# Two-layer transformer trunk with pooling, memory attention and differential attention

A Trainium2 kernel in Tile, and a series of changes to it. Each change is traced through the code, then its result is given.

The kernel streams all weights from HBM through `Feed`, which loads raw tiles, splits each 512-column piece into a rounded `hi` part and a residual `lo` part, and hands out blocks in the order of use. Weight matmuls form the hi·hi, hi·lo and lo·hi products in PSUM, whose eight banks are divided among the tags "mm", "st", "t", "s" and "o". Work that would stall the TensorEngine, such as norm statistics and attention stages, is deferred with `at(d, fn)` and issued by `tick()`, which runs after every fourth weight block or once per wide step. Layer 0 mixes by windowed pooling and memory attention, layer 1 by differential and memory attention, and each ends in a squared-ReLU feed-forward part that adds into `resid`. Data dependencies follow the order in which the code issues reads and writes, and a tile's slot returns once its last accessor is done.

## The inputs

The reference program's inputs, by name, type and shape:

~~~text
x: float32 [1, 256, 2048]
mem: float32 [1, 256, 2048]
mix_norm: float32 [2, 2048]
w_in: float32 [2, 2048, 2048]
w_out: float32 [2, 2048, 2048]
mem_norm: float32 [2, 2048]
w_mem_kv: float32 [2, 2048, 1024]
mem_q_norm: float32 [2, 128]
mem_k_norm: float32 [2, 128]
ffn_norm: float32 [2, 2048]
w_ff1: float32 [2, 2048, 8192]
w_ff2: float32 [2, 8192, 2048]
pool_w: float32 [1, 4, 384, 384]
pool_scale: float32 [1, 1536]
kv_norm: float32 [2048]
w_kv: float32 [2048, 3072]
k_norm: float32 [64]
q_norm: float32 [1, 64]
diff_lambda: float32 [1, 4, 64]
subln_norm: float32 [1, 128]
~~~

## The kernel

This version passes the check below.

~~~python
import math
from contextlib import ExitStack
import numpy as np
import concourse.bass as bass
import concourse.tile as tile
from concourse import mybir
from concourse._compat import with_exitstack
F32 = mybir.dt.float32
F32R = mybir.dt.float32r
BF16 = mybir.dt.bfloat16
AF = mybir.ActivationFunctionType
ALU = mybir.AluOpType
AX = mybir.AxisListType
PSUM = bass.MemoryType.PSUM
P = 128
T = 256
NK = 16
HEADS = 12
EPS = 1e-6
LAM_INIT = 0.8 - 0.6 * math.exp(-0.3)
NH = 725
NBLK = 5796
CN = 0.5 ** (1.0 / 3.0)
LNC = math.log(CN)
G_MIX, G_MEM, G_FFN, G_KV = 0, 32, 64, 96
G_PS, G_MQ, G_MK, G_QN, G_KN, G_SUB = 112, 124, 126, 128, 130, 132
NPAR = 133
C_ID, C_MASK, C_COS, C_SIN, C_INV = 0, 128, 256, 512, 768
NCST = 784
NLAM = 256
WIN = (2, 4, 8, 16)
class Feed:
    AHEAD = 4
    def __init__(self, nc, wst, wpool):
        self.nc, self.wst, self.wpool = nc, wst, wpool
        self.order = []
        self.pos = 0
        self.loaded = 0
        self.raw = {}
        self.split = {}
        self.done = 0
    def load(self, upto):
        while self.loaded < min(upto, NH):
            h = self.loaded
            n = min(1024, (NBLK - 8 * h) * P)
            t = self.wpool.tile([P, 1024], F32, tag="raw", bufs=3, name=f"raw{h}")
            step = 512 if h == 0 else 1024
            for c in range(0, n, step):
                m = min(step, n - c)
                self.nc.sync.dma_start(t[:, c : c + m], self.wst[h, :, c : c + m])
            self.raw[h] = t
            self.loaded += 1
    def fill(self, q):
        nq = NBLK // 4
        while self.done < min(q + 1 + self.AHEAD, nq):
            i = self.done
            self.load(i // 2 + 3)
            src = self.raw[i // 2][:, (i % 2) * 512 : (i % 2) * 512 + 512]
            hi = self.wpool.tile([P, 512], F32R, tag="hi", bufs=5, name=f"hi{i}")
            lo = self.wpool.tile([P, 512], F32R, tag="lo", bufs=5, name=f"lo{i}")
            self.nc.scalar.copy(hi, src)
            self.nc.vector.tensor_sub(lo, src, hi.bitcast(F32))
            self.split[i] = (hi, lo)
            if i % 2:
                del self.raw[i // 2]
            self.done += 1
    def block(self, what):
        q, j = divmod(self.pos, 4)
        self.fill(q)
        self.order.append(what)
        self.pos += 1
        hi, lo = self.split[q]
        s = slice(j * P, j * P + P)
        if j == 3:
            del self.split[q]
        return hi[:, s], lo[:, s]
    def wide(self, what):
        q, j = divmod(self.pos, 4)
        assert j == 0
        self.fill(q)
        self.order.append(what)
        self.pos += 4
        return self.split.pop(q)
@with_exitstack
def trunk(ctx: ExitStack, tc: tile.TileContext, xT, memT, par, lam, cst, wst, yT):
    nc = tc.nc
    cp = ctx.enter_context(tc.tile_pool(name="cp", bufs=1))
    sp = ctx.enter_context(tc.tile_pool(name="sp", bufs=1))
    wp = ctx.enter_context(tc.tile_pool(name="wp", bufs=1))
    tp = ctx.enter_context(tc.tile_pool(name="tp", bufs=1))
    pp = ctx.enter_context(tc.tile_pool(name="pp", bufs=1, space=PSUM))
    nc.scalar.preload_act_table_set("natural_log_exp_and_others")
    feed = Feed(nc, wst, wp)
    pend = {}
    now = [0]
    def at(d, fn):
        pend.setdefault(now[0] + d, []).append(fn)
    def tick():
        now[0] += 1
        for fn in pend.pop(now[0], []):
            fn()
    def flush():
        while pend:
            tick()
    def vt(name, bufs=9):
        return tp.tile([P, T], F32, tag="v", bufs=bufs, name=name)
    def mmt(name):
        return pp.tile([P, 512], F32, tag="mm", bufs=3, name=name)
    def stt(out, a, s, b, op0, op1, **kw):
        nc.vector.scalar_tensor_tensor(out=out, in0=a, scalar=s, in1=b, op0=op0, op1=op1, **kw)
    param = cp.tile([P, NPAR], F32, name="param")
    const = cp.tile([P, NCST], F32, name="const")
    lamt = cp.tile([P, NLAM], F32, name="lamt")
    memraw = sp.tile([P, NK, T], F32, tag="S1", name="memraw")
    resid = cp.tile([P, NK, T], F32, name="resid")
    nc.sync.dma_start(param, par)
    def load_mem(k, n):
        nc.sync.dma_start(memraw[:, k : k + n, :], memT[:, k : k + n, :])
    def load_x(k, n):
        nc.sync.dma_start(resid[:, k : k + n, :], xT[:, k : k + n, :])
    load_mem(0, 1)
    feed.load(1)
    load_mem(1, 2)
    feed.load(2)
    load_mem(3, 2)
    feed.load(3)
    nc.gpsimd.dma_start(const, cst)
    nc.gpsimd.dma_start(lamt, lam)
    ident = const[:, C_ID : C_ID + P]
    ones_d = cp.tile([P, P], F32, name="ones_d")
    ones_h = cp.tile([P, P], F32, name="ones_h")
    ones_b = cp.tile([P, P], F32, name="ones_b")
    eps = cp.tile([P, 1], F32, name="eps")
    lnc = cp.tile([P, 1], F32, name="lnc")
    nc.vector.memset(ones_d, 1.0 / 2048)
    nc.vector.memset(eps, EPS)
    nc.vector.memset(lnc, LNC)
    nc.gpsimd.memset(ones_h, 1.0 / 128)
    nc.gpsimd.memset(ones_b, 0.0)
    nc.gpsimd.memset(ones_b[0:64, 0:64], 1.0 / 64)
    nc.gpsimd.memset(ones_b[64:128, 64:128], 1.0 / 64)
    def gcol(c):
        return param[:, c : c + 1]
    def rsqrt(out, mean):
        l = vt("rs_l")
        nc.scalar.activation(l, mean, AF.Ln, bias=eps)
        h = vt("rs_h")
        nc.scalar.activation(h, l, AF.Exp, bias=lnc, scale=-0.5)
        t = vt("rs_t")
        nc.scalar.activation(t, h, AF.Square)
        t2 = vt("rs_t2")
        stt(t2, mean, EPS, t, ALU.add, ALU.mult)
        stt(out, t2, 3.0 * CN * CN, h, ALU.subtract, ALU.mult, reverse0=True)
    def rsqrt_cols(out, v):
        n = v.shape[-1]
        w = [tp.tile([P, 8], F32, tag="w8", bufs=8, name="rc")[:, :n] for _ in range(4)]
        nc.scalar.activation(w[0], v, AF.Ln)
        nc.scalar.activation(w[1], w[0], AF.Exp, bias=lnc, scale=-0.5)
        nc.vector.tensor_mul(w[2], w[1], w[1])
        nc.vector.tensor_mul(w[3], w[2], v)
        stt(out, w[3], 3.0 * CN * CN, w[1], ALU.subtract, ALU.mult, reverse0=True)
    def stat(name):
        return pp.tile([P, T], F32, tag="st", bufs=1, name=name)
    def split_gain(dst, src, g):
        nc.scalar.activation(dst[:, 0:T], src, AF.Copy, scale=g)
        stt(dst[:, T : 2 * T], src, g, dst[:, 0:T].bitcast(F32), ALU.mult, ALU.subtract)
    def split_plain(dst, src):
        nc.scalar.copy(dst[:, 0:T], src)
        nc.vector.tensor_sub(dst[:, T : 2 * T], src, dst[:, 0:T].bitcast(F32))
    def a_part(ps, w, l, n, ks, xs, first=True, last=True):
        for i, k in enumerate(ks):
            hi, lo = feed.block((w, l, k, n, 1))
            nc.tensor.matmul(ps, hi, xs[:, k, :], start=first and i == 0, stop=False)
            nc.tensor.matmul(
                ps[:, T : 2 * T], lo, xs[:, k, 0:T], start=False, stop=last and i == len(ks) - 1
            )
            if feed.pos % 4 == 0:
                tick()
    def c_tile(ps, w, l, n, ks, xs):
        for i, k in enumerate(ks):
            hi, lo = feed.block((w, l, k, n, 1))
            nc.tensor.matmul(ps[:, 0:T], hi, xs[:, k, 0:T], start=i == 0, stop=False)
            nc.tensor.matmul(ps[:, 0:T], hi, xs[:, k, T : 2 * T], start=False, stop=False)
            nc.tensor.matmul(ps[:, 0:T], lo, xs[:, k, 0:T], start=False, stop=i == len(ks) - 1)
            if feed.pos % 4 == 0:
                tick()
    def wide_step(ps, what, xs, k):
        hi, lo = feed.wide(what)
        for t in range(2):
            xh = xs[:, k, t * P : t * P + P]
            xl = xs[:, k, T + t * P : T + t * P + P]
            nc.tensor.matmul(ps[t], xl, hi, start=k == 0, stop=False)
            nc.tensor.matmul(ps[t], xh, hi, start=False, stop=False)
            nc.tensor.matmul(ps[t], xh, lo, start=False, stop=k == NK - 1)
        tick()
    def b_tile(ps, w, l, c, xs):
        for k in range(NK):
            wide_step(ps, (w, l, k, c, 4), xs, k)
    def rstd_from(name):
        st = stat("st_" + name)
        nc.tensor.matmul(st, ones_d, acc[name], start=True, stop=True)
        r = cp.tile([P, T], F32, tag="r_" + name, name="r_" + name)
        rsqrt(r, st)
        return r
    def columns(name, bc):
        t = pp.tile([P, 512], F32, tag="t", bufs=1, name="tc_" + name)
        for i in range(2):
            nc.tensor.transpose(t[:, i * P : i * P + P], bc[:, i * P : i * P + P], ident)
        col = cp.tile([P, 2], F32, tag="c_" + name, name="c_" + name)
        nc.vector.tensor_copy(col, t.rearrange("p (a b) -> p a b", b=P)[:, 0:2, 0])
        col2 = cp.tile([P, 2], F32, tag="d_" + name, name="d_" + name)
        nc.vector.tensor_mul(col2, col, col)
        return col, col2
    def mem_norm(src, r, gain, dst, lag=2):
        nc.vector.tensor_mul(dst, src, r)
        sq = vt("mn_sq")
        nc.scalar.activation(sq, dst, AF.Square)
        def stats():
            st = stat("st_mn")
            nc.tensor.matmul(st, ones_h, sq, start=True, stop=True)
            y = vt("mn_y")
            rsqrt(y, st)
            stt(dst, dst, gain, y, ALU.mult, ALU.mult)
        at(lag, stats)
    def mem_head(src, gq, cols, k, v, e, pT, out):
        q = tp.tile([P, T], F32, tag="q", bufs=2, name="mq")
        sq = vt("mq_sq")
        nc.scalar.activation(q, src, AF.Copy, scale=gq)
        nc.scalar.activation(sq, src, AF.Square)
        y = tp.tile([P, 2], F32, tag="m2", bufs=12, name="mq_y")
        def stats():
            st = stat("st_mq")
            for t in range(2):
                nc.tensor.matmul(
                    st[:, 2 * t : 2 * t + 2], sq[:, t * P : t * P + P], ones_h[:, 0:2],
                    start=True, stop=True,
                )
            v2 = tp.tile([P, 2], F32, tag="m2", bufs=12, name="mq_v")
            nc.vector.tensor_mul(v2, st[:, 0:4].rearrange("p (a b) -> p a b", b=2)[:, :, 0], cols[1])
            nc.vector.tensor_scalar_add(v2, v2, EPS)
            rsqrt_cols(y, v2)
            nc.vector.tensor_mul(y, y, cols[0])
        def scores():
            s = pp.tile([P, 2, T], F32, tag="s", bufs=2, name="ms")
            for t in range(2):
                nc.tensor.matmul(s[:, t, :], q[:, t * P : t * P + P], k, start=True, stop=True)
            m = tp.tile([P, 2], F32, tag="m2", bufs=12, name="mm_max")
            nc.vector.tensor_reduce(out=m, in_=s, axis=AX.X, op=ALU.max, negate=True)
            nc.vector.tensor_mul(m, m, y)
            z = tp.tile([P, 2], F32, tag="m2", bufs=12, name="mm_sum")
            for t in range(2):
                nc.scalar.activation(
                    e[:, t, :], s[:, t, :], AF.Exp, bias=m[:, t : t + 1], scale=y[:, t : t + 1],
                    accum_out=z[:, t : t + 1],
                )
            zr = tp.tile([P, 2], F32, tag="m2", bufs=12, name="mm_rec")
            nc.vector.reciprocal(zr, z)
            for t in range(2):
                nc.vector.tensor_scalar_mul(e[:, t, :], e[:, t, :], zr[:, t : t + 1])
        def turn():
            t4 = pp.tile([P, 2, T], F32, tag="t", bufs=1, name="mt")
            for mb in range(2):
                for t in range(2):
                    nc.tensor.transpose(
                        t4[:, mb, t * P : t * P + P], e[:, t, mb * P : mb * P + P], ident
                    )
            nc.scalar.copy(pT, t4)
        def pv():
            o = pp.tile([P, T], F32, tag="o", bufs=1, name="mo")
            for mb in range(2):
                nc.tensor.matmul(o, v(mb), pT[:, mb, :], start=mb == 0, stop=mb == 1)
            nc.scalar.copy(out[:, 0:T], o)
            nc.vector.tensor_sub(out[:, T : 2 * T], o, out[:, 0:T].bitcast(F32))
        at(1, stats)
        at(2, scores)
        at(5, turn)
        at(6, pv)
    def mem_gain(l):
        g = cp.tile([P, 1], F32, tag=f"mqg{l}", name=f"mqg{l}")
        nc.vector.tensor_scalar_mul(g, gcol(G_MQ + l), 128.0 ** -0.5)
        return g
    acc = {}
    def add_square(key, src, first, act=False):
        if first:
            acc[key] = tp.tile([P, T], F32, tag="acc", bufs=2, name="acc")
            nc.gpsimd.tensor_mul(acc[key], src, src)
            return
        sq = tp.tile([P, T], F32, tag="psq", bufs=3, name="psq")
        if act:
            nc.scalar.activation(sq, src, AF.Square)
        else:
            nc.gpsimd.tensor_mul(sq, src, src)
        nc.gpsimd.tensor_add(acc[key], acc[key], sq)
    def resid_add(ps, n):
        nc.vector.tensor_add(resid[:, n, :], resid[:, n, :], ps[:, 0:T])
        nc.vector.tensor_add(resid[:, n, :], resid[:, n, :], ps[:, T : 2 * T])
    def resid_done(n, splits):
        for dst, g in splits:
            split_gain(dst[:, n, :], resid[:, n, :], gcol(g + n))
        add_square("x", resid[:, n, :], n == 0)
    def ffn(l, xs, sz, last):
        zs = {}
        r = [None]
        def up(q):
            z = sp.tile([P, NK, 512], F32R, tag=sz[q % 2], name=f"z{l}_{q}")
            zs[q] = z
            for i in range(NK):
                ps = mmt("ff1")
                a_part(ps, "w_ff1", l, q * NK + i, range(NK), xs)
                if r[0] is None:
                    r[0] = rstd_from("x")
                c = vt("ff_c")
                nc.scalar.copy(c, ps[:, T : 2 * T])
                y = vt("ff_y")
                nc.vector.tensor_add(y, ps[:, 0:T], c)
                stt(y, y, 0.0, r[0], ALU.max, ALU.mult)
                z2 = vt("ff_z2")
                nc.scalar.activation(z2, y, AF.Square)
                nc.scalar.copy(z[:, i, 0:T], z2)
                nc.vector.tensor_sub(z[:, i, T : 2 * T], z2, z[:, i, 0:T].bitcast(F32))
        def down(q, done):
            z = zs.pop(q)
            for n in range(NK):
                ps = mmt("ff2")
                for i in range(NK):
                    hi, lo = feed.block(("w_ff2", l, q * NK + i, n, 1))
                    nc.tensor.matmul(ps, hi, z[:, i, :], start=i == 0, stop=False)
                    nc.tensor.matmul(
                        ps[:, T : 2 * T], lo, z[:, i, 0:T], start=False, stop=i == NK - 1
                    )
                    if feed.pos % 4 == 0:
                        tick()
                resid_add(ps, n)
                if done:
                    done(n)
        up(0)
        up(1)
        down(0, None)
        up(2)
        down(1, None)
        up(3)
        down(2, None)
        return lambda done: down(3, done)
    big = sp.tile([P, 6144], F32, tag="big", name="big0")
    ups = [big[:, i * 816 : i * 816 + 816].rearrange("p (c t) -> p c t", c=3) for i in range(2)]
    sbs = [
        big[:, 1632 + i * 816 : 1632 + i * 816 + 816].rearrange("p (c t) -> p c t", c=3)
        for i in range(2)
    ]
    mk = big[:, 3264:4288].rearrange("p (h t) -> p h t", h=4)
    ebuf = [
        big[:, 4288 + i * 512 : 4800 + i * 512].rearrange("p (a t) -> p a t", a=2) for i in range(2)
    ]
    pTb = big[:, 5312:5824].rearrange("p (a t) -> p a t", a=2)
    for u in ups:
        nc.vector.memset(u[:, :, 0:16], 0.0)
    mv = cp.tile([P, 2, 512], F32, name="mv")
    mems = sp.tile([P, NK, 512], F32R, tag="S0", name="mems0")
    xs = sp.tile([P, NK, 512], F32R, tag="S2", name="xs0")
    def mem_chunk(k):
        split_gain(mems[:, k, :], memraw[:, k, :], gcol(G_MEM + k))
        add_square("mem", memraw[:, k, :], k == 0)
    def x_chunk(k):
        split_gain(xs[:, k, :], resid[:, k, :], gcol(G_MIX + k))
        add_square("x", resid[:, k, :], k == 0, act=True)
    mem_chunk(0)
    kps = [mmt("mk0") for _ in range(3)] + [pp.tile([P, 512], F32, tag="o", bufs=1, name="mk0")]
    vps = [pp.tile([P, 512], F32, tag="s", bufs=2, name="mv0") for _ in range(2)]
    for k in range(NK):
        if k + 1 < NK:
            mem_chunk(k + 1)
        if k % 2 == 0 and k + 5 < NK:
            load_mem(k + 5, min(2, NK - k - 5))
        if k % 2 == 0:
            load_x(k, 2)
        if k >= 4:
            x_chunk(k - 4)
        for n in range(4):
            hi, lo = feed.block(("w_mem_kv", 0, k, n, 1))
            ps = kps[n][:, 0:T]
            nc.tensor.matmul(ps, hi, mems[:, k, 0:T], start=k == 0, stop=False)
            nc.tensor.matmul(ps, hi, mems[:, k, T : 2 * T], start=False, stop=False)
            nc.tensor.matmul(ps, lo, mems[:, k, 0:T], start=False, stop=k == NK - 1)
        tick()
        wide_step(vps, ("w_mem_kv", 0, k, 1, 4), mems, k)
    for k in range(12, NK):
        x_chunk(k)
    mem_r = rstd_from("mem")
    mem_c = columns("mem", mem_r)
    for n in range(4):
        mem_norm(kps[n][:, 0:T], mem_r, gcol(G_MK + 0), mk[:, n, :], 2 + n)
    for t in range(2):
        nc.scalar.activation(mv[:, t, :], vps[t], AF.Copy, scale=mem_c[0][:, t : t + 1])
    cat = sp.tile([P, NK, 512], F32R, tag="S0", name="cat0")
    mqg0 = mem_gain(0)
    r_x = c_x = None
    for h in range(4):
        ps = mmt("mq0")
        c_tile(ps, "w_in", 0, 12 + h, range(NK), xs)
        if h == 0:
            r_x = rstd_from("x")
            c_x = columns("x", r_x)
        mem_head(
            ps[:, 0:T], mqg0, c_x, mk[:, h, :], lambda mb, h=h: mv[:, mb, h * P : h * P + P],
            ebuf[h % 2], pTb, cat[:, 12 + h, :],
        )
    pooled = sp.tile([P, 12, 512], F32R, tag="S1", name="pooled")
    def group_u(g):
        up = ups[g % 2]
        for c in range(3):
            ps = mmt("u")
            c_tile(ps, "w_in", 0, 3 * g + c, range(NK), xs)
            nc.vector.tensor_mul(up[:, c, 16:], ps[:, 0:T], r_x)
        w = WIN[g]
        cur = up
        for s in range(g + 1):
            d = 1 << s
            lo = 2 * d - 1
            nxt = sbs[s % 2]
            nc.vector.tensor_add(nxt[:, :, lo:], cur[:, :, lo:], cur[:, :, lo - d : 272 - d])
            cur = nxt
        res = sbs[(g + 1) % 2][:, :, 16:]
        stt(res, cur[:, :, 16:], 1.0 / w, up[:, :, 16:], ALU.mult, ALU.subtract)
        inv = const[:, C_INV : C_INV + w].unsqueeze(1).to_broadcast([P, 3, w])
        nc.vector.tensor_mul(res[:, :, 0:w], cur[:, :, 16 : 16 + w], inv)
        nc.vector.tensor_sub(res[:, :, 0:w], res[:, :, 0:w], up[:, :, 16 : 16 + w])
        for c in range(3):
            split_plain(pooled[:, 3 * g + c, :], res[:, c, :])
    def group_w(g, tag="mm"):
        for n in range(3):
            ps = pp.tile([P, 512], F32, tag=tag, bufs=2 if tag == "s" else 3, name="pw")
            for i in range(3):
                hi, lo = feed.block(("pool_w", g, i, n, 1))
                x_i = pooled[:, 3 * g + i, :]
                nc.tensor.matmul(ps[:, 0:T], hi, x_i[:, 0:T], start=i == 0, stop=False)
                nc.tensor.matmul(ps[:, 0:T], hi, x_i[:, T : 2 * T], start=False, stop=False)
                nc.tensor.matmul(ps[:, 0:T], lo, x_i[:, 0:T], start=False, stop=i == 2)
                if feed.pos % 4 == 0:
                    tick()
            split_gain(cat[:, 3 * g + n, :], ps[:, 0:T], gcol(G_PS + 3 * g + n))
    def out_tiles(l, cat, ks, lead, fx, between):
        first = [mmt("wo") for _ in range(3)]
        for n in range(3):
            a_part(first[n], "w_out", l, n, ks[:lead], cat, last=False)
        between()
        for n in range(NK):
            if n < 3:
                ps = first[n]
                a_part(ps, "w_out", l, n, ks[lead:], cat, first=False)
            else:
                ps = mmt("wo")
                a_part(ps, "w_out", l, n, ks, cat)
            resid_add(ps, n)
            resid_done(n, [(fx, G_FFN + 16 * l)])
    group_u(3)
    group_u(2)
    group_w(3)
    group_u(1)
    group_w(2)
    group_u(0)
    group_w(1)
    def last_group():
        group_w(0, "s")
        flush()
    fx = sp.tile([P, NK, 512], F32R, tag="S2", name="fx0")
    order0 = [9, 10, 11, 6, 7, 8, 3, 4, 5, 12, 13, 14, 15, 0, 1, 2]
    out_tiles(0, cat, order0, 13, fx, last_group)
    down = ffn(0, fx, ("S1", "S0"), False)
    x_kv = sp.tile([P, NK, 512], F32R, tag="S2", name="x_kv")
    x_mx = sp.tile([P, NK, 512], F32R, tag="S1", name="x_mx")
    down(lambda n: resid_done(n, [(x_kv, G_KV), (x_mx, G_MIX + 16)]))
    kv = sp.tile([P, 6144], F32, tag="big", name="big1")
    kT = kv[:, 0:3072].rearrange("p (c t) -> p c t", c=12)
    vv = kv[:, 3072:6144].rearrange("p (a d) -> p a d", a=2)
    def rope_tables(g, scale):
        tabs = []
        for i, c in enumerate((C_COS, C_SIN)):
            t = cp.tile([P, T], F32, tag=f"rope{i}", name=f"rope{i}")
            nc.vector.tensor_scalar(
                out=t, in0=const[:, c : c + T], scalar1=gcol(g + i), scalar2=scale,
                op0=ALU.mult, op1=ALU.mult,
            )
            tabs.append(t)
        return tabs
    swap = [i + 8 for i in range(8)] + list(range(8)) + list(range(16, 32))
    def k_norm(src, r, tabs, dst, lag=2):
        raw = tp.tile([P, T], F32, tag="raw2", bufs=3, name="qk_raw")
        nc.vector.tensor_mul(raw, src, r)
        sq = vt("qk_sq")
        nc.scalar.activation(sq, raw, AF.Square)
        sh = vt("qk_sh")
        nc.vector.stream_shuffle(sh, raw, swap)
        t1 = vt("qk_t1")
        nc.gpsimd.tensor_mul(t1, raw, tabs[0])
        nc.vector.tensor_mul(sh, sh, tabs[1])
        t3 = vt("qk_t3")
        nc.vector.tensor_add(t3, t1, sh)
        def stats():
            st = stat("st_qk")
            nc.tensor.matmul(st, ones_b, sq, start=True, stop=True)
            y = vt("qk_y")
            rsqrt(y, st)
            nc.vector.tensor_mul(dst, t3, y)
        at(lag, stats)
    mems1 = sp.tile([P, NK, 512], F32R, tag="S0", name="mems1")
    def mem_again(p):
        t = wp.tile([P, 4, T], F32, tag="raw", bufs=3, name="memraw1")
        nc.sync.dma_start(t, memT[:, 4 * p : 4 * p + 4, :])
        for k in range(4):
            at(
                6 + 2 * k,
                lambda k=k: split_gain(mems1[:, 4 * p + k, :], t[:, k, :], gcol(G_MEM + 16 + 4 * p + k)),
            )
    for p in range(4):
        at(46 + 9 * p, lambda p=p: mem_again(p))
    r1 = None
    ktab = rope_tables(G_KN, 1.0)
    for n in range(12):
        ps = mmt("k1")
        c_tile(ps, "w_kv", 0, n, range(NK), x_kv)
        if r1 is None:
            r1 = rstd_from("x")
            c1 = columns("x", r1)
        k_norm(ps[:, 0:T], r1, ktab, kT[:, n, :])
    for c in range(3):
        ps = [mmt("v1a"), mmt("v1b")]
        b_tile(ps, "w_kv", 0, 3 + c, x_kv)
        for t in range(2):
            nc.scalar.activation(
                vv[:, t, 512 * c : 512 * c + 512], ps[t], AF.Copy, scale=c1[0][:, t : t + 1]
            )
    att = sp.tile([P, 8192], F32, tag="S2", name="att")
    mk1 = att[:, 0:1024].rearrange("p (h t) -> p h t", h=4)
    mqg1 = mem_gain(1)
    for n in range(4):
        ps = mmt("mk1")
        c_tile(ps, "w_mem_kv", 1, n, range(NK), mems1)
        mem_norm(ps[:, 0:T], mem_r, gcol(G_MK + 1), mk1[:, n, :])
    ps = [mmt("mv1a"), mmt("mv1b")]
    b_tile(ps, "w_mem_kv", 1, 1, mems1)
    mv1 = att[:, 1024:2048].rearrange("p (a d) -> p a d", a=2)
    for t in range(2):
        nc.scalar.activation(mv1[:, t, :], ps[t], AF.Copy, scale=mem_c[0][:, t : t + 1])
    e1b = [att[:, 2048 + i * 512 : 2560 + i * 512].rearrange("p (m t) -> p m t", m=2) for i in range(2)]
    e0b = [att[:, 3072 + i * 256 : 3328 + i * 256].rearrange("p (m t) -> p m t", m=2) for i in range(2)]
    ab = [att[:, 3584 + i * 384 : 3968 + i * 384] for i in range(2)]
    aTb = [att[:, 4352 + i * 384 : 4736 + i * 384] for i in range(2)]
    pT1 = att[:, 5120:5632].rearrange("p (a t) -> p a t", a=2)
    qb = [att[:, 5632 + i * 256 : 5888 + i * 256] for i in range(6)]
    em1 = [att[:, 7168 + i * 512 : 7680 + i * 512].rearrange("p (a t) -> p a t", a=2) for i in range(2)]
    lp = lamt.rearrange("p (a d) -> p a d", a=4)
    ld = tp.tile([P, 2], F32, tag="m2", bufs=12, name="ld")
    for i in range(2):
        lt = vt("lt")
        nc.vector.tensor_mul(lt[:, 0:64], lp[:, 2 * i, :], lp[:, 2 * i + 1, :])
        nc.vector.tensor_reduce(out=ld[:, i : i + 1], in_=lt[:, 0:64], axis=AX.X, op=ALU.add)
    le = tp.tile([P, 2], F32, tag="m2", bufs=12, name="le")
    nc.scalar.activation(le, ld, AF.Exp)
    nlam = cp.tile([P, 1], F32, name="nlam")
    nc.vector.tensor_sub(nlam, le[:, 1:2], le[:, 0:1])
    nc.vector.tensor_scalar_add(nlam, nlam, -LAM_INIT)
    gsub = cp.tile([P, 1], F32, name="gsub")
    nc.vector.tensor_scalar_mul(gsub, gcol(G_SUB), 1.0 - LAM_INIT)
    ones_p = cp.tile([P, 2], F32, name="ones_p")
    nc.vector.tensor_copy(ones_p, ones_b[:, 0:P:64])
    idb = cp.tile([P, P], BF16, name="idb")
    nc.vector.tensor_copy(idb, ident)
    mkb = cp.tile([P, P], BF16, name="mkb")
    nc.vector.tensor_copy(mkb, const[:, C_MASK : C_MASK + P])
    cat1 = sp.tile([P, NK, 512], F32R, tag="S0", name="cat1")
    def q_rope(src, dst, sq):
        raw = tp.tile([P, T], F32, tag="raw2", bufs=3, name="q_raw")
        nc.scalar.copy(raw, src)
        nc.scalar.activation(sq, raw, AF.Square)
        sh = vt("q_sh")
        nc.vector.stream_shuffle(sh, raw, swap)
        t1 = vt("q_t1")
        nc.gpsimd.tensor_mul(t1, raw, qtab[0])
        nc.vector.tensor_mul(sh, sh, qtab[1])
        nc.vector.tensor_add(dst, t1, sh)
    def pair_stats(sqs, y):
        def go():
            st = stat("st_q")
            for t in range(2):
                for m in range(2):
                    c = 4 * t + 2 * m
                    nc.tensor.matmul(
                        st[:, c : c + 2], sqs[m][:, t * P : t * P + P], ones_p,
                        start=True, stop=True,
                    )
            v = tp.tile([P, 8], F32, tag="w8", bufs=8, name="pv")
            for t in range(2):
                nc.vector.tensor_scalar(
                    out=v[:, 4 * t : 4 * t + 4], in0=st[:, 4 * t : 4 * t + 4],
                    scalar1=c1[1][:, t : t + 1], scalar2=EPS, op0=ALU.mult, op1=ALU.add,
                )
            rsqrt_cols(y, v)
            for t in range(2):
                nc.vector.tensor_scalar_mul(
                    y[:, 4 * t : 4 * t + 4], y[:, 4 * t : 4 * t + 4], c1[0][:, t : t + 1]
                )
        return go
    def diff_head(h, q1, q2, y, lag):
        hh = (h % 2) * 64
        j = h // 2
        e1, e0, a, aT = e1b[h % 2], e0b[h % 2], ab[h % 2], aTb[h % 2]
        yh = y.rearrange("p (t m h) -> p t m h", t=2, m=2)[:, :, :, h % 2]
        def scores():
            s1 = pp.tile([P, 2, T], F32, tag="s", bufs=2, name="s1")
            s0 = pp.tile([P, 2, P], F32, tag="s", bufs=2, name="s0")
            for m, q in enumerate((q1, q2)):
                kk = kT[hh : hh + 64, 6 * m + j, :]
                nc.tensor.matmul(s1[:, m, :], q[hh : hh + 64, P:T], kk, start=True, stop=False)
                nc.tensor.matmul(s1[:, m, P:T], idb, mkb, start=False, stop=True)
            for m, q in enumerate((q1, q2)):
                kk = kT[hh : hh + 64, 6 * m + j, 0:P]
                nc.tensor.matmul(s0[:, m, :], q[hh : hh + 64, 0:P], kk, start=True, stop=False)
                nc.tensor.matmul(s0[:, m, :], idb, mkb, start=False, stop=True)
            mx = tp.tile([P, 4], F32, tag="m4", bufs=6, name="mx")
            z = tp.tile([P, 4], F32, tag="m4", bufs=6, name="z")
            for i, t, s, e in ((0, 1, s1, e1), (2, 0, s0, e0)):
                mi = mx[:, i : i + 2]
                nc.vector.tensor_reduce(out=mi, in_=s, axis=AX.X, op=ALU.max, negate=True)
                nc.vector.tensor_mul(mi, mi, yh[:, t, :])
                for m in range(2):
                    nc.scalar.activation(
                        e[:, m, :], s[:, m, :], AF.Exp, bias=mx[:, i + m : i + m + 1],
                        scale=yh[:, t, m : m + 1], accum_out=z[:, i + m : i + m + 1],
                    )
            zr = tp.tile([P, 4], F32, tag="m4", bufs=6, name="zr")
            nc.vector.reciprocal(zr, z)
            zl = tp.tile([P, 2], F32, tag="m2", bufs=12, name="zl")
            nc.vector.tensor_scalar_mul(zl, zr.rearrange("p (i m) -> p i m", m=2)[:, :, 1], nlam)
            for i, e, dst in ((0, e1, a[:, P : P + T]), (1, e0, a[:, 0:P])):
                nc.vector.tensor_scalar_mul(e[:, 1, :], e[:, 1, :], zl[:, i : i + 1])
                stt(dst, e[:, 0, :], zr[:, 2 * i : 2 * i + 1], e[:, 1, :], ALU.mult, ALU.add)
        def turn():
            t3 = pp.tile([P, 384], F32, tag="t", bufs=1, name="dt")
            for i in range(3):
                nc.tensor.transpose(t3[:, i * P : i * P + P], a[:, i * P : i * P + P], ident)
            nc.scalar.copy(aT, t3)
        def pv():
            o = pp.tile([P, 2, P], F32, tag="o", bufs=1, name="do")
            hs = slice(h * P, h * P + P)
            nc.tensor.matmul(o[:, 0, :], aT[:, 0:P], vv[:, 0, hs], start=True, stop=True)
            nc.tensor.matmul(o[:, 1, :], aT[:, P:T], vv[:, 0, hs], start=True, stop=False)
            nc.tensor.matmul(o[:, 1, :], aT[:, T : T + P], vv[:, 1, hs], start=False, stop=True)
            osb = tp.tile([P, 2, P], F32, tag="osb", bufs=2, name="osb")
            nc.vector.tensor_copy(osb, o)
            ss = tp.tile([P, 2], F32, tag="m2", bufs=12, name="o_ss")
            junk = vt("o_sq")
            for t in range(2):
                nc.scalar.activation(
                    junk[:, t * P : t * P + P], osb[:, t, :], AF.Square, accum_out=ss[:, t : t + 1]
                )
            v = tp.tile([P, 2], F32, tag="m2", bufs=12, name="o_v")
            nc.vector.tensor_scalar(
                out=v, in0=ss, scalar1=1.0 / P, scalar2=EPS, op0=ALU.mult, op1=ALU.add
            )
            yo = tp.tile([P, 2], F32, tag="m2", bufs=12, name="o_y")
            rsqrt_cols(yo, v)
            for t in range(2):
                nc.vector.tensor_scalar_mul(osb[:, t, :], osb[:, t, :], yo[:, t : t + 1])
            def back():
                f = pp.tile([P, T], F32, tag="st", bufs=1, name="o_t")
                for t in range(2):
                    nc.tensor.transpose(f[:, t * P : t * P + P], osb[:, t, :], ident)
                split_gain(cat1[:, h, :], f, gsub)
            at(4, back)
        at(lag, scores)
        at(lag + 3, turn)
        at(lag + 4, pv)
    qtab = rope_tables(G_QN, 0.125)
    for j in range(6):
        qs, sqs = [], []
        for m in range(2):
            ps = mmt("q1")
            c_tile(ps, "w_in", 1, 6 * m + j, range(NK), x_mx)
            q = qb[(2 * j + m) % 6]
            sq = tp.tile([P, T], F32, tag="qsq", bufs=3, name="qsq")
            q_rope(ps[:, 0:T], q, sq)
            qs.append(q)
            sqs.append(sq)
        y = tp.tile([P, 8], F32, tag="y8", bufs=3, name="y8")
        at(1, pair_stats(sqs, y))
        diff_head(2 * j, qs[0], qs[1], y, 2)
        diff_head(2 * j + 1, qs[0], qs[1], y, 5)
    for h in range(4):
        ps = mmt("mq1")
        c_tile(ps, "w_in", 1, 12 + h, range(NK), x_mx)
        mem_head(
            ps[:, 0:T], mqg1, c1, mk1[:, h, :], lambda mb, h=h: mv1[:, mb, h * P : h * P + P],
            em1[h % 2], pT1, cat1[:, 12 + h, :],
        )
    fx1 = sp.tile([P, NK, 512], F32R, tag="S1", name="fx1")
    out_tiles(1, cat1, list(range(NK)), 12, fx1, flush)
    down = ffn(1, fx1, ("S2", "S0"), True)
    def store(n):
        queue = nc.sync if n >= 13 else nc.gpsimd
        queue.dma_start(yT[:, n, :], resid[:, n, :])
    down(store)
    assert feed.pos == NBLK, feed.pos
    return feed.order
def _constants():
    c = np.zeros((P, NCST), np.float32)
    c[:, C_ID : C_ID + P] = np.eye(P)
    c[:, C_MASK : C_MASK + P] = np.where(np.arange(P)[None, :] > np.arange(P)[:, None], -1e30, 0.0)
    pos = np.arange(T, dtype=np.float32)
    inv = np.float32(500000.0) ** (-(np.arange(8, dtype=np.float32) * np.float32(2.0)) / np.float32(16.0))
    ang = (pos[:, None] * inv[None, :].astype(np.float32)).astype(np.float32)
    cos, sin = np.cos(ang).T, np.sin(ang).T
    c[:, C_COS : C_COS + T] = 1.0
    for b in (0, 64):
        c[b : b + 8, C_COS : C_COS + T] = cos
        c[b + 8 : b + 16, C_COS : C_COS + T] = cos
        c[b : b + 8, C_SIN : C_SIN + T] = -sin
        c[b + 8 : b + 16, C_SIN : C_SIN + T] = sin
    c[:, C_INV : C_INV + 16] = (1.0 / np.arange(1, 17)).astype(np.float32)
    return c
def _params(a):
    p = np.zeros((P, NPAR), np.float32)
    for l in range(2):
        p[:, G_MIX + 16 * l : G_MIX + 16 * l + 16] = a["mix_norm"][l].reshape(16, P).T
        p[:, G_MEM + 16 * l : G_MEM + 16 * l + 16] = a["mem_norm"][l].reshape(16, P).T
        p[:, G_FFN + 16 * l : G_FFN + 16 * l + 16] = a["ffn_norm"][l].reshape(16, P).T
        p[:, G_MQ + l] = a["mem_q_norm"][l]
        p[:, G_MK + l] = a["mem_k_norm"][l]
    p[:, G_KV : G_KV + 16] = a["kv_norm"].reshape(16, P).T
    p[:, G_PS : G_PS + 12] = a["pool_scale"][0].reshape(12, P).T
    turn = np.arange(64)
    turn[0:8], turn[8:16] = np.arange(8, 16), np.arange(0, 8)
    for c, g in ((G_QN, a["q_norm"][0]), (G_KN, a["k_norm"])):
        for b in (0, 64):
            p[b : b + 64, c] = g
            p[b : b + 64, c + 1] = g[turn]
    p[:, G_SUB] = a["subln_norm"][0]
    return p
def kernel(**inputs):
    import concourse.bacc as _bacc
    from concourse.bass_utils import run_bass_kernel_spmd as _run
    a = {k: np.asarray(v) for k, v in inputs.items()}
    def chunks(v):
        return np.ascontiguousarray(v.reshape(T, NK, P).transpose(2, 1, 0))
    arrays = {
        "in_x": chunks(a["x"][0]),
        "in_mem": chunks(a["mem"][0]),
        "in_par": _params(a),
        "in_lam": np.ascontiguousarray(np.broadcast_to(a["diff_lambda"][0].reshape(1, NLAM), (P, NLAM))),
        "in_cst": _constants(),
    }
    nc = _bacc.Bacc("TRN2", target_bir_lowering=False, num_devices=1)
    args = [
        nc.dram_tensor(n, v.shape, mybir.dt.from_np(v.dtype), kind="ExternalInput").ap()
        for n, v in arrays.items()
    ]
    args.append(nc.dram_tensor("in_w", (NH, P, 1024), F32, kind="ExternalInput").ap())
    args.append(nc.dram_tensor("out_y", (P, NK, T), F32, kind="ExternalOutput").ap())
    with tile.TileContext(nc) as tc:
        order = trunk(tc, *args)
    w = np.zeros((NH, P, 1024), np.float32)
    mats = {n: a[n] for n in ("w_in", "w_out", "w_mem_kv", "w_ff1", "w_ff2")}
    mats["pool_w"] = a["pool_w"][0]
    mats["w_kv"] = a["w_kv"][None]
    pos = 0
    for name, l, k, n, width in order:
        h, b = divmod(pos, 8)
        s = width * P
        w[h, :, b * P : b * P + s] = mats[name][l, k * P : k * P + P, n * s : n * s + s]
        pos += width
    arrays["in_w"] = w
    r = _run(nc, [arrays], core_ids=[0])
    y = r.results[0]["out_y"]
    return np.ascontiguousarray(y.transpose(2, 1, 0)).reshape(1, T, NK * P)
~~~

## The check

Each version is built for the chip and then run in the instruction-level simulator with its race detector on. The run must end, and the outputs must be finite and agree with the reference within bounds. A version can fail by a data race (a PSUM bank conflict among them), a semaphore race, a deadlock, NaN or inf, wrong values, a read of memory that it has not written, or a refusal by the build. The simulator fills memory that was never written with NaN and refuses most reads of bytes that still belong to an earlier tile. Tile gives a tile its slot at its first write; tiles of one tag take their slots in the order in which the code first writes them, while other ready work may be reordered; a deadlock over slots is found when the kernel is built.

## Change 1, to the kernel above

~~~diff
--- before.py
+++ after.py
@@ -322,15 +322,23 @@
             z = zs.pop(q)
             for n in range(NK):
                 ps = mmt("ff2")
+                end = l == 1 and q == 3 and n == NK - 1
                 for i in range(NK):
                     hi, lo = feed.block(("w_ff2", l, q * NK + i, n, 1))
-                    nc.tensor.matmul(ps, hi, z[:, i, :], start=i == 0, stop=False)
-                    nc.tensor.matmul(
-                        ps[:, T : 2 * T], lo, z[:, i, 0:T], start=False, stop=i == NK - 1
-                    )
+                    a, b = i == 0, i == NK - 1
+                    if end:
+                        nc.tensor.matmul(ps[:, 0:T], hi, z[:, i, 0:T], start=a, stop=False)
+                        nc.tensor.matmul(ps[:, 0:T], hi, z[:, i, T : 2 * T], start=False, stop=False)
+                        nc.tensor.matmul(ps[:, 0:T], lo, z[:, i, 0:T], start=False, stop=b)
+                    else:
+                        nc.tensor.matmul(ps, hi, z[:, i, :], start=a, stop=False)
+                        nc.tensor.matmul(ps[:, T : 2 * T], lo, z[:, i, 0:T], start=False, stop=b)
                     if feed.pos % 4 == 0:
                         tick()
-                resid_add(ps, n)
+                if end:
+                    nc.vector.tensor_add(resid[:, n, :], resid[:, n, :], ps[:, 0:T])
+                else:
+                    resid_add(ps, n)
                 if done:
                     done(n)
         up(0)
@@ -375,6 +383,8 @@
             load_x(k, 2)
         if k >= 4:
             x_chunk(k - 4)
+        if k == 14:
+            mem_r = rstd_from("mem")
         for n in range(4):
             hi, lo = feed.block(("w_mem_kv", 0, k, n, 1))
             ps = kps[n][:, 0:T]
~~~

The change accumulates layer 1's last `ff2` tile wholly in `ps[:, 0:T]` with a single residual add, and adds a call `rstd_from("mem")` at `k == 14` while keeping the later one. Two things are to be checked: whether `acc["mem"]` holds all sixteen squares at the earlier call and both `r_mem` tiles can share one slot, and whether all products of the last tile reach `ps[:, 0:T]`.

In iteration `k` the call `mem_chunk(k + 1)` stands above the new lines, and `mem_chunk(0)` runs before the loop. At `k == 14` chunk 15 has been issued, so the `ones_d` matmul reads `acc["mem"]` after all sixteen squares. It writes the "st" bank, which neither `kps` nor `vps` uses. The tag `r_mem` has one slot. The first tile is written by the last `stt` of `rsqrt` and has no reader, because `mem_r` is rebound before `columns("mem", mem_r)`. Its slot returns after that write, and the second tile is computed into it from the same `acc["mem"]`.

For `l == 1`, `q == 3`, `n == 15`, each of the 16 steps issues hi with z-high, hi with z-low and lo with z-high, the same three products that otherwise fill two halves. `start=a` is true on one matmul only, which overwrites `ps[:, 0:T]`; the other 47 accumulate there. The single `tensor_add` reads just that half, so the unwritten `ps[:, T : 2 * T]` stays unread and `store(15)` sends the full sum.

Verdict: it passes the check.

Result: the version passed the check.

## Change 2, to the kernel above

~~~diff
--- before.py
+++ after.py
@@ -383,8 +383,9 @@
             nc.tensor.matmul(ps, lo, mems[:, k, 0:T], start=False, stop=k == NK - 1)
         tick()
         wide_step(vps, ("w_mem_kv", 0, k, 1, 4), mems, k)
-    for k in range(12, NK):
-        x_chunk(k)
+    load_x(14, 2)
+    for k in range(10, NK):
+        at(k - 9, lambda k=k: x_chunk(k))
     mem_r = rstd_from("mem")
     mem_c = columns("mem", mem_r)
     for n in range(4):
~~~

The change issues `load_x(14, 2)` after the loop and replaces the trailing `x_chunk` calls by calls for chunks 10 to 15, deferred one per tick. Two things are to be checked: whether each `xs[:, k, :]` is written before the first `mq0` `c_tile` reads it, and whether `acc["x"]` holds each chunk's square exactly once when `rstd_from("x")` reads it.

In the loop `x_chunk(k - 4)` reaches chunk 11 at `k == 15`, so chunks 0 to 11 of `xs` are written. The deferred calls put chunks 10 to 15 at ticks 1 to 6, chunk 13 at tick 4. The feed stands at block 128, a multiple of four, so the first `mq0` `c_tile` ticks after `i` = 3, 7, 11 and 15. Chunk 12 is split at the third tick, before `i` = 12. At `i` = 13 the matmul on `xs[:, k, 0:T]` reads chunk 13, whose `split_gain` is issued only after `i` = 15. The read precedes the write in the code, so it meets bytes of `xs` that were not yet written.

`rstd_from("x")` runs after that `c_tile`. The loop has added squares 0 to 11, and ticks 1 to 4 add 10 and 11 again, then 12 and 13; 14 and 15 are due at ticks 5 and 6. The sum doubles two chunks and lacks two. This second fault stands behind the `c_tile`, so the read of chunk 13 is met first. The repeated `load_x(14, 2)` brings the same bytes.

Verdict: it reads memory that it has not written, or goes out of bounds.

Result: the version read memory that it had not written, or went out of bounds.

~~~text
RuntimeError: Attempt to read data for sbuf tensor xs0_106 (id: 22) accessed memory that's uninitialized
~~~

## Change 3, to the kernel above

~~~diff
--- before.py
+++ after.py
@@ -460,7 +460,7 @@
     group_u(0)
     group_w(1)
     def last_group():
-        group_w(0, "s")
+        group_w(0)
         flush()
     fx = sp.tile([P, NK, 512], F32R, tag="S2", name="fx0")
     order0 = [9, 10, 11, 6, 7, 8, 3, 4, 5, 12, 13, 14, 15, 0, 1, 2]
@@ -523,7 +523,7 @@
             c1 = columns("x", r1)
         k_norm(ps[:, 0:T], r1, ktab, kT[:, n, :])
     for c in range(3):
-        ps = [mmt("v1a"), mmt("v1b")]
+        ps = [pp.tile([P, 512], F32, tag="s", bufs=2, name="v1") if c % 2 else mmt("v1") for _ in range(2)]
         b_tile(ps, "w_kv", 0, 3 + c, x_kv)
         for t in range(2):
             nc.scalar.activation(
~~~

The change lets `last_group` call `group_w(0)` with its default tag "mm", and places the middle pair of `v1` tiles under tag "s". Two things are to be checked: whether an "mm" slot can come free for `pw` while the three `wo` tiles in `first` are open, and whether both "s" slots are free when the `v1` tiles are first written.

When `out_tiles` calls `between()`, the three `wo` tiles of `first` have taken 13 of their 16 `w_out` steps, and they occupy all three "mm" slots. Such a slot returns after `resid_add(ps, n)`, which follows `a_part(ps, "w_out", l, n, ks[lead:], cat, first=False)`. With `lead` 13, `order0[13:]` is 0, 1, 2, so these matmuls read chunks 0, 1 and 2 of `cat`. `group_w(0)` writes exactly those chunks, by `split_gain` from `pw`, and with its default tag the first `pw` asks for an "mm" slot while none of three is free.

For `c % 2` the two `v1` tiles come after layer 0's feed-forward part. Of the earlier "s" tiles, the `mv0` pair is read out by the copies into `mv` and each `ms` inside its own `scores` call, so both "s" slots are free there.

The circle is closed at the first place. `pw` waits for a `wo` slot, `wo` waits for its last three steps, those steps wait for chunks 0 to 2 of `cat`, and these wait for `pw`. The build finds that no member can proceed.

Verdict: it deadlocks.

Result: the version deadlocked.

~~~text
DeadlockException: Deadlock detected!
Tile rope0_13233 (needed by I-13234, InstTensorScalarPtr from kernel.py::479) is waiting for a slot of tag 'rope0' (without tag= or offset=, a tile's tag is its name) of pool 'cp' (bufs=1); all of that tag's slots are held by rope0_10970.
Tile rope1_13235 (needed by I-13236, InstTensorScalarPtr from kernel.py::479) is waiting for a slot of tag 'rope1' (without tag= or offset=, a tile's tag is its name) of pool 'cp' (bufs=1); all of that tag's slots are held by rope1_10972.
Tile hi117_2484 (needed by I-2486, InstTensorCopy from kernel.py::61) is waiting for a slot of tag 'hi' of pool 'wp' (bufs=5); all of that tag's slots are held by hi112_2417, hi113_2429, hi114_2443, hi115_2455, hi116_2469.
[cut]
~~~

## Change 4, on top of change 1

~~~diff
--- before.py
+++ after.py
@@ -124,8 +124,8 @@
     feed.load(2)
     load_mem(3, 2)
     feed.load(3)
-    nc.gpsimd.dma_start(const, cst)
-    nc.gpsimd.dma_start(lamt, lam)
+    nc.sync.dma_start(const, cst)
+    nc.sync.dma_start(lamt, lam)
     ident = const[:, C_ID : C_ID + P]
     ones_d = cp.tile([P, P], F32, name="ones_d")
     ones_h = cp.tile([P, P], F32, name="ones_h")
@@ -271,10 +271,10 @@
                 nc.tensor.matmul(o, v(mb), pT[:, mb, :], start=mb == 0, stop=mb == 1)
             nc.scalar.copy(out[:, 0:T], o)
             nc.vector.tensor_sub(out[:, T : 2 * T], o, out[:, 0:T].bitcast(F32))
-        at(1, stats)
-        at(2, scores)
-        at(5, turn)
-        at(6, pv)
+        at(2, stats)
+        at(3, scores)
+        at(7, turn)
+        at(9, pv)
     def mem_gain(l):
         g = cp.tile([P, 1], F32, tag=f"mqg{l}", name=f"mqg{l}")
         nc.vector.tensor_scalar_mul(g, gcol(G_MQ + l), 128.0 ** -0.5)
@@ -395,7 +395,6 @@
         wide_step(vps, ("w_mem_kv", 0, k, 1, 4), mems, k)
     for k in range(12, NK):
         x_chunk(k)
-    mem_r = rstd_from("mem")
     mem_c = columns("mem", mem_r)
     for n in range(4):
         mem_norm(kps[n][:, 0:T], mem_r, gcol(G_MK + 0), mk[:, n, :], 2 + n)
@@ -403,15 +402,14 @@
         nc.scalar.activation(mv[:, t, :], vps[t], AF.Copy, scale=mem_c[0][:, t : t + 1])
     cat = sp.tile([P, NK, 512], F32R, tag="S0", name="cat0")
     mqg0 = mem_gain(0)
-    r_x = c_x = None
+    x_r, x_c = [], []
+    at(3, lambda: x_r.append(rstd_from("x")))
+    at(5, lambda: x_c.extend(columns("x", x_r[0])))
     for h in range(4):
         ps = mmt("mq0")
         c_tile(ps, "w_in", 0, 12 + h, range(NK), xs)
-        if h == 0:
-            r_x = rstd_from("x")
-            c_x = columns("x", r_x)
         mem_head(
-            ps[:, 0:T], mqg0, c_x, mk[:, h, :], lambda mb, h=h: mv[:, mb, h * P : h * P + P],
+            ps[:, 0:T], mqg0, x_c, mk[:, h, :], lambda mb, h=h: mv[:, mb, h * P : h * P + P],
             ebuf[h % 2], pTb, cat[:, 12 + h, :],
         )
     pooled = sp.tile([P, 12, 512], F32R, tag="S1", name="pooled")
@@ -420,25 +418,30 @@
         for c in range(3):
             ps = mmt("u")
             c_tile(ps, "w_in", 0, 3 * g + c, range(NK), xs)
-            nc.vector.tensor_mul(up[:, c, 16:], ps[:, 0:T], r_x)
+            nc.vector.tensor_mul(up[:, c, 16:], ps[:, 0:T], x_r[0])
         w = WIN[g]
+        steps = []
         cur = up
-        for s in range(g + 1):
-            d = 1 << s
+        for i in range(g + 1):
+            d = 1 << i
             lo = 2 * d - 1
-            nxt = sbs[s % 2]
-            nc.vector.tensor_add(nxt[:, :, lo:], cur[:, :, lo:], cur[:, :, lo - d : 272 - d])
+            nxt = sbs[i % 2]
+            steps.append((nxt[:, :, lo:], cur[:, :, lo:], cur[:, :, lo - d : 272 - d]))
             cur = nxt
+        for i, (o, a, b) in enumerate(steps):
+            at(i + 1, lambda o=o, a=a, b=b: nc.vector.tensor_add(o, a, b))
         res = sbs[(g + 1) % 2][:, :, 16:]
-        stt(res, cur[:, :, 16:], 1.0 / w, up[:, :, 16:], ALU.mult, ALU.subtract)
-        inv = const[:, C_INV : C_INV + w].unsqueeze(1).to_broadcast([P, 3, w])
-        nc.vector.tensor_mul(res[:, :, 0:w], cur[:, :, 16 : 16 + w], inv)
-        nc.vector.tensor_sub(res[:, :, 0:w], res[:, :, 0:w], up[:, :, 16 : 16 + w])
+        def mean():
+            stt(res, cur[:, :, 16:], 1.0 / w, up[:, :, 16:], ALU.mult, ALU.subtract)
+            inv = const[:, C_INV : C_INV + w].unsqueeze(1).to_broadcast([P, 3, w])
+            nc.vector.tensor_mul(res[:, :, 0:w], cur[:, :, 16 : 16 + w], inv)
+            nc.vector.tensor_sub(res[:, :, 0:w], res[:, :, 0:w], up[:, :, 16 : 16 + w])
+        at(g + 2, mean)
         for c in range(3):
-            split_plain(pooled[:, 3 * g + c, :], res[:, c, :])
-    def group_w(g, tag="mm"):
+            at(g + 3 + c, lambda c=c: split_plain(pooled[:, 3 * g + c, :], res[:, c, :]))
+    def group_w(g):
         for n in range(3):
-            ps = pp.tile([P, 512], F32, tag=tag, bufs=2 if tag == "s" else 3, name="pw")
+            ps = pp.tile([P, 512], F32, tag="s", bufs=2, name="pw")
             for i in range(3):
                 hi, lo = feed.block(("pool_w", g, i, n, 1))
                 x_i = pooled[:, 3 * g + i, :]
@@ -470,7 +473,7 @@
     group_u(0)
     group_w(1)
     def last_group():
-        group_w(0, "s")
+        group_w(0)
         flush()
     fx = sp.tile([P, NK, 512], F32R, tag="S2", name="fx0")
     order0 = [9, 10, 11, 6, 7, 8, 3, 4, 5, 12, 13, 14, 15, 0, 1, 2]
@@ -533,7 +536,7 @@
             c1 = columns("x", r1)
         k_norm(ps[:, 0:T], r1, ktab, kT[:, n, :])
     for c in range(3):
-        ps = [mmt("v1a"), mmt("v1b")]
+        ps = [pp.tile([P, 512], F32, tag="s", bufs=2, name="v1") if c % 2 else mmt("v1") for _ in range(2)]
         b_tile(ps, "w_kv", 0, 3 + c, x_kv)
         for t in range(2):
             nc.scalar.activation(
@@ -546,7 +549,7 @@
         ps = mmt("mk1")
         c_tile(ps, "w_mem_kv", 1, n, range(NK), mems1)
         mem_norm(ps[:, 0:T], mem_r, gcol(G_MK + 1), mk1[:, n, :])
-    ps = [mmt("mv1a"), mmt("mv1b")]
+    ps = [pp.tile([P, 512], F32, tag="s", bufs=2, name="mv1") for _ in range(2)]
     b_tile(ps, "w_mem_kv", 1, 1, mems1)
     mv1 = att[:, 1024:2048].rearrange("p (a d) -> p a d", a=2)
     for t in range(2):
@@ -678,8 +681,8 @@
                 split_gain(cat1[:, h, :], f, gsub)
             at(4, back)
         at(lag, scores)
-        at(lag + 3, turn)
-        at(lag + 4, pv)
+        at(lag + 4, turn)
+        at(lag + 6, pv)
     qtab = rope_tables(G_QN, 0.125)
     for j in range(6):
         qs, sqs = [], []
@@ -693,8 +696,8 @@
             sqs.append(sq)
         y = tp.tile([P, 8], F32, tag="y8", bufs=3, name="y8")
         at(1, pair_stats(sqs, y))
-        diff_head(2 * j, qs[0], qs[1], y, 2)
-        diff_head(2 * j + 1, qs[0], qs[1], y, 5)
+        diff_head(2 * j, qs[0], qs[1], y, 3)
+        diff_head(2 * j + 1, qs[0], qs[1], y, 6)
     for h in range(4):
         ps = mmt("mq1")
         c_tile(ps, "w_in", 1, 12 + h, range(NK), x_mx)
~~~

The change defers the `x` statistics, pooling steps and attention stages to later ticks, moves several PSUM tiles to "s" and two loads to `nc.sync`, and drops the second `rstd_from("mem")`. Two things are to be checked: whether deferred writes to `pooled` and `cat1` precede their reads in `group_w` and `out_tiles`, and whether `x_r` and `x_c` are filled before `stats` and `group_u` use them.

Each `c_tile` brings four ticks, so a `group_u` brings twelve. `group_u(3)` finishes its splits at tick 8, and `group_w(3)` follows the twelve ticks of `group_u(2)`. Groups 2 and 1 finish at ticks 7 and 6, and a `group_w` of two ticks plus a `group_u` of twelve precede their readers. Group 0 finishes at tick 5; `group_w(1)` and 39 `w_out` blocks give twelve ticks, and its `pw` takes "s", not the "mm" slots held by `first`. So `sbs` and `pooled` are settled each time. Head 11 reaches `back` at 6 + 6 + 4 = 16, and the four `mq1` tiles supply 16 ticks before chunk 11 of `cat1` is read. The last memory `pv` precedes `ks[12:]` because `flush` stands between.

`x_r` is filled at tick 3 and `x_c` at tick 5, both after the last `x_chunk`. Head 0 is registered at tick 4 with the list itself, and its `stats` index it at tick 6. `group_u(3)` reads `x_r[0]` after more than sixteen ticks. `mem_r` comes from `k == 14`, after all sixteen squares. No pending stage needs an "s" slot while the `v1` or `mv1` pair holds both.

Verdict: it passes the check.

Result: the version passed the check.

## Change 5, to the kernel above

~~~diff
--- before.py
+++ after.py
@@ -271,10 +271,10 @@
                 nc.tensor.matmul(o, v(mb), pT[:, mb, :], start=mb == 0, stop=mb == 1)
             nc.scalar.copy(out[:, 0:T], o)
             nc.vector.tensor_sub(out[:, T : 2 * T], o, out[:, 0:T].bitcast(F32))
-        at(1, stats)
-        at(2, scores)
-        at(5, turn)
-        at(6, pv)
+        at(2, stats)
+        at(3, scores)
+        at(7, turn)
+        at(9, pv)
     def mem_gain(l):
         g = cp.tile([P, 1], F32, tag=f"mqg{l}", name=f"mqg{l}")
         nc.vector.tensor_scalar_mul(g, gcol(G_MQ + l), 128.0 ** -0.5)
~~~

The change schedules the four deferred stages of `mem_head` at ticks 2, 3, 7 and 9 in place of 1, 2, 5 and 6. Two things are to be checked: whether each head's `pv` reads the shared `pT` buffer before the next head's `turn` overwrites it, and whether the last heads' writes to `cat` and `cat1` precede the `out_tiles` matmuls that read them.

Consecutive heads are one `c_tile` of 16 blocks apart, which is four ticks in both layers. Counted from a head's own call, `turn` writes `pT` at tick 7 and `pv` reads it at tick 9. The next head's `turn` comes at 4 + 7 = 11, two ticks after that read, so `pT` keeps its contents. The buffer `e` alternates by `h % 2`: it is filled at 3, read at 7 and refilled at 8 + 3 = 11. The `q` tag has two slots, and `scores` reads `q` at 3, before the next head writes its own at 4.

In layer 0 the last `pv`, at tick 9, falls within the twelve ticks of `group_u(3)`, which stands before `out_tiles` reads chunks 12 to 15 of `cat`. In layer 1 the first loop of `out_tiles` covers `ks[:12]`, the chunks of the differential heads, whose last `back` is due 13 ticks after its call, with 16 available. Its 36 blocks give nine ticks, and `flush` as `between` runs whatever is pending. The matmuls on `ks[lead:]` follow, so chunks 12 to 15 of `cat1` are written first.

Verdict: it passes the check.

Result: the version passed the check.

## Change 6, to the kernel above

~~~diff
--- before.py
+++ after.py
@@ -102,7 +102,7 @@
     def flush():
         while pend:
             tick()
-    def vt(name, bufs=9):
+    def vt(name, bufs=12):
         return tp.tile([P, T], F32, tag="v", bufs=bufs, name=name)
     def mmt(name):
         return pp.tile([P, 512], F32, tag="mm", bufs=3, name=name)
~~~

The change raises the default number of slots for tag "v" in `vt` from 9 to 12. Two things are to be checked: whether three more `[P, T]` F32 slots in `tp` fit in a partition of SBUF beside `cp`, `sp` and `wp`, and whether the `rsqrt` temporaries and deferred squares keep their contents until their last readers under the new rotation.

A `[P, T]` F32 tile takes 1,024 bytes per partition, so "v" grows from 9,216 to 12,288. In `tp`, the tags `q`, `acc` and `osb` add 2,048 each, `psq`, `raw2` and `qsq` add 3,072 each, and `w8`, `m2`, `y8` and `m4`, padded to 32 bytes per slot, add 928, which makes 28,576. `sp` holds `S0`, `S1` and `S2` at 32,768 each and `big` at 24,576, together 122,880. `wp` holds three `raw` of 4,096 and ten `hi` and `lo` of 2,048, together 32,768. `cp` comes to 31,680, more than half of it `resid`. The sum is 215,904 bytes. The Trainium skill's page on SBUF gives 224 KiB per partition less 16 KiB of descriptor scratch, which is about 208 KiB. The pools exceed it by about 3,000 bytes.

A "v" tile keeps its slot until its last reader is done whatever the slot count, so the `rsqrt` temporaries and deferred squares are safe under twelve slots.

Capacity decides. `tp` is opened after `cp`, `sp` and `wp`, and the space they leave is too small for it.

Verdict: the build refuses it.

Result: the version was refused by the build.

~~~text
ValueError: Not enough space for pool "tp" with 27.90625 kb per partition, max_allocated=0 in MemoryType.SB. There was 24.90625 kb per partition left
  Pool allocated at kernel.py:90
  line 759, in kernel: order = trunk(tc, *args)
~~~
